# A change to a kernel

A Trainium2 kernel in raw Bass. Each change is traced through the code before it is run; then its result is given, and at the end why.

## The inputs

From the reference program:

~~~python
D_MODEL = 1024
BATCH = 1
SEQ = 512
DEPTH = 1
DEC_BATCH = 8
DEC_SEQ = 16
PAST_LEN = 512
CHUNK = 64
N_MEM = 256
EPS = 1e-6
GDN_HEADS = 4
GDN_DK = 128
GDN_DV = 128
GDN_CONV = 4
GDN_QK = GDN_HEADS * GDN_DK
GDN_V = GDN_HEADS * GDN_DV
GDN_CONV_DIM = 2 * GDN_QK + GDN_V
SC_DIM = 256
SC_GROUPS = 4
SC_CONV = 3
SB_HEADS = 4
SB_DH = 64
SB_W = SB_HEADS * SB_DH
SB_BLOCK = 128
D_MIX = GDN_V + SC_DIM + SB_W
IN_SIZES = (GDN_QK, GDN_QK, GDN_V, GDN_V, GDN_HEADS, GDN_HEADS,
            SC_DIM, SC_DIM, SC_DIM, SB_W, SB_W, SB_W)
D_IN = 2 * GDN_QK + 2 * GDN_V + 2 * GDN_HEADS + 3 * SC_DIM + 3 * SB_W
MEM_HEADS = 4
MEM_DH = 128
MEM_W = MEM_HEADS * MEM_DH
D_FF = 2816
FFN_CONV = 3
kernel_name = "hybrid_streaming_encoder_step"
F32 = jnp.float32
~~~

The reference program's inputs, by name, type and shape:

~~~text
x_prompt: float32 [1, 512, 1024]
x_sample: float32 [8, 16, 1024]
mem_prompt: float32 [1, 256, 1024]
state_gdn: float32 [1, 8, 4, 128, 128]
cache_gdn_conv: float32 [1, 8, 3, 1536]
cache_sc_conv: float32 [1, 8, 2, 256]
cache_sb_k: float32 [1, 8, 512, 4, 64]
cache_sb_v: float32 [1, 8, 512, 4, 64]
cache_mem_k: float32 [1, 8, 256, 4, 128]
cache_mem_v: float32 [1, 8, 256, 4, 128]
cache_ffn_conv: float32 [1, 8, 2, 2816]
norm_mix_g: float32 [1, 1024]
w_in: float32 [1, 1024, 3592]
gdn_conv_w: float32 [1, 4, 1536]
gdn_A_log: float32 [1, 4]
gdn_dt_bias: float32 [1, 4]
gdn_norm_g: float32 [1, 128]
sc_conv_w: float32 [1, 3, 256]
sc_norm_g: float32 [1, 256]
sb_norm_g: float32 [1, 256]
w_mix_out: float32 [1, 1024, 1024]
norm_mem_g: float32 [1, 1024]
mem_in_norm_g: float32 [1, 1024]
w_mq: float32 [1, 1024, 512]
w_mk: float32 [1, 1024, 512]
w_mv: float32 [1, 1024, 512]
mq_norm_g: float32 [1, 128]
mk_norm_g: float32 [1, 128]
w_mo: float32 [1, 512, 1024]
norm_ffn_g: float32 [1, 1024]
w_gate: float32 [1, 1024, 2816]
w_up: float32 [1, 1024, 2816]
ffn_conv_w: float32 [1, 3, 2816]
w_down: float32 [1, 2816, 1024]
~~~

## The kernel

This version passes the check below. Parts that the changes do not touch are left out, as marked.

~~~python
import concourse.bass as bass
from concourse import mybir
from contextlib import ExitStack
import math
F32 = mybir.dt.float32
F32R = mybir.dt.float32r
ALU = mybir.AluOpType
ACT = mybir.ActivationFunctionType
AX = mybir.AxisListType
P = 128
D_MODEL, SEQ, DEC_BATCH, DEC_SEQ, PAST_LEN = 1024, 512, 8, 16, 512
KD = D_MODEL // P
TOK = SEQ + DEC_BATCH * DEC_SEQ
PT = SEQ // P
NT = TOK // P
HALF = TOK // 2
N_MEM, EPS = 256, 1e-6
HEADS, DK = 4, 128
GDN_DIM = 3 * HEADS * DK
SC_DIM, SB_W, SB_DH = 256, 256, 64
D_IN = 3592
D_FF = 2816
FT = D_FF // P
GAB = 2048
# ... lines 25 to 31 stand in the diff
BLOCK = 64
LM_RING = 12
X_PARTS = 4
SAMPLE_LEVELS = 4
LANE_SIZES = (("w8", 64), ("cacheT", 288), ("cacheS", 32), ("gmk", 128), ("gcw", 48), ("scw", 6), ("gout", 8), ("gmq", 1),
              ("dtb", 4), ("alog", 4))
# ... lines 38 to 43 left out
EARLY = 1152
# ... lines 45 to 50 left out
CQ = R3 + 16 * TOK * 4
KT = CQ + 2 * TOK * 4
YB = KT + 2 * TOK * 4
TILE = 2048
DEEP = 4
# ... lines 56 to 61 left out
def hybrid_step(nc, A, O):
    ctx = ExitStack()
    with ctx:
        at_r5 = [R5]
        def at(name, shape, offset, dt=F32):
            return nc.alloc_sbuf_tensor_at(name, shape, dt, offset=offset)
        def keep(name, shape, dt=F32):
            n = 4
            for s in shape[1:]:
                n *= s
            t = at(name, shape, at_r5[0], dt)
            at_r5[0] += (n + 31) // 32 * 32
            return t
        def sem(name):
            return ctx.enter_context(nc.semaphore(name))
        def spread(ap, axis, shape):
            return ap.unsqueeze(axis).to_broadcast(shape)
# ... lines 79 to 95 left out
        XT = [at(f"XT{n}", [P, HEADS, P], EARLY + TILE * n) for n in range(NT)]
        qkD = [at(f"qkD{n}", [P, HEADS, P], EARLY + TILE * (NT + n) if n < 2 else RF + TILE * (n - 2)) for n in range(NT)]
        LT = [at(f"LT{n}", [P, HEADS, P], R5 + TILE * n) for n in range(NT)]
        BT = TILE // 2
        XTb = [at(f"XTb{n}", [P, HEADS, BLOCK], R0 + TILE * (1, 1, 3, 3, 5)[n] + BT * (n % 2)) for n in range(NT)]
        Xb = [at(f"Xb{n}", [P, HEADS, BLOCK], MEMV - 4096 + BT * n if n < PT else R0 + TILE * 5 + BT) for n in range(NT)]
        lmb = [at(f"lmb{n}", [P, HEADS, BLOCK], MEMV + BT * n if n < PT else CQ + BT * (n - PT)) for n in range(LM_RING)]
        stS = at("stS", [P, DEC_BATCH, HEADS, P], R1 + 20480)
        stP = [at(f"stP{n}", [P, HEADS, P], R1 + 20480 + 16384 + 2048 * n) for n in range(2)]
        mkraw = [at(f"mkraw{n}", [P, 2, 512], R1 + 12288 + 4096 * n if n < 7 else EARLY) for n in range(DEC_BATCH)]
        kmT = [at(f"kmT{n}", [P, HEADS, N_MEM], EARLY + 4096 * n if n < 3 else R5 + 3328 + 4096 * (n - 3) if n < 5
                  else R1 + 4096 * (n - 5)) for n in range(DEC_BATCH)]
# ... lines 108 to 114 stand in the diff
        mxlo = at("mxlo", [P, KD, TOK], R1, F32R)
        sqA = [at(f"sqA{n}", [P, TOK], EARLY + 2560 * n if n < 4 else RF + 2560 * (n - 4) if n < 7 else SLOT[3]) for n in range(8)]
        sumrow = at("sumrow", [P, TOK], EARLY + 4 * 2560)
        qdiag = [at(f"qdiag{n}", [P, HEADS, P], EARLY + TILE * n) for n in range(2)]
# ... lines 119 to 126 left out
        cq = at("cq", [P, 2, TOK], CQ)
# ... lines 128 to 135 left out
        mrow = [at(f"mrow{n}", [P, D_MODEL], CQ + 4096 * n) for n in range(2)]
# ... lines 137 to 150 left out
        pz = [at(f"pz{n}", [P, HEADS, 2, P], RF + 2 * TILE * n) for n in range(2)]
# ... lines 152 to 157 left out
        v1, v2, v3 = [at(f"v{n + 1}", [P, HALF], (RF + 3 * TILE, R0 + 12288, R0 + 13568)[n]) for n in range(3)]
        lead_hi, lead_lo = [at(f"lead_{n}", [P, LEAD, TOK], R0 + LEAD * TOK * 4 * i, F32R) for i, n in enumerate(("hi", "lo"))]
        first_hi, first_lo = [at(f"first_{n}", [P, FIRST, TOK], EARLY + FIRST * TOK * 4 * i, F32R) for i, n in enumerate(("hi", "lo"))]
        ckv = keep("ckv", [P, NT, 512])
        yc = keep("yc", [P, 2, TOK])
        scC = at("scC", [P, 2, TOK], at_r5[0] - 2 * TOK * 4)
        w8pad = at("w8pad", [P, KD, 32], MEMV)
        memkT = keep("memkT", [P, HEADS, N_MEM])
        assert at_r5[0] == MEMV
        memv = keep("memv", [P, 2, 512])
        at_cb = at_r5[0]
        cb = [keep(f"cb{n}", [P, 672]) for n in range(2)]
        LTb = [at(f"LTb{n}", [P, HEADS, BLOCK], at_cb + BT * n) for n in range(NT)]
        smp_v, smp_kb, smp_kd = [at(f"smp_{n}", [P, HEADS, P], o) for n, o in
                                 (("v", at_cb), ("kb", at_cb + 2688), ("kd", RF + 3 * TILE))]
        xn3 = [at(f"xn3{n}", [P, D_MODEL], at_r5[0] - 2 * 2688 - 4096 * (2 - n)) for n in range(2)]
        junk3 = at("junk3", [P, D_MODEL], at_r5[0] - 2 * 2688)
        ident = keep("ident", [P, P])
        ones = keep("ones", [P, P])
        uptri = keep("uptri", [P, P])
        up16 = keep("up16", [P, P])
        same16 = keep("same16", [P, P])
        same64 = keep("same64", [P, P])
        lmask = keep("lmask", [P, LEVELS, P])
# ... lines 182 to 191 left out
        bident = keep("bident", [P, BLOCK])
        newm = keep("newm", [P, 224])
        newi = keep("newi", [P, 224])
        own8 = keep("own8", [P, DEC_BATCH])
        add4 = keep("add4", [P, 8])
        lanes = keep("lanes", [P, LANES])
        epsc = keep("epsc", [P, 1])
        nA = keep("nA", [P, HEADS])
# ... lines 200 to 204 left out
        gmk, gcw, scw = lane("gmk", DK), lane("gcw", 12, 4), lane("scw", 2, 3)
        gout, gmq, dtb, alog = lane("gout", 8), lane("gmq", 1), lane("dtb", HEADS), lane("alog", HEADS)
        stat = keep("stat", [P, 3, 40])
        gains = keep("gains", [P, 2, KD])
# ... lines 209 to 221 stand in the diff
        etot = keep("etot", [P, NT, HEADS])
        etotS = keep("etotS", [P, HEADS, DEC_BATCH])
        cst = keep("cst", [P, 12, 27])
        scst = keep("scst", [P, 2, 18])
# ... lines 226 to 230 left out
        bank = [ctx.enter_context(nc.psum_tensor(f"bank{b}", [P, 512], F32)) for b in range(8)]
        bank_full = [sem(f"bank_full{b}") for b in range(8)]
        bank_free = [sem(f"bank_free{b}") for b in range(8)]
        w_loaded = [sem(f"w_loaded{n}") for n in range(3)]
        s = {n: sem(n) for n in (
# ... lines 236 to 242 stand in the diff
            "max_ready", "prob_ready", "om_hi", "qz_ready", "ffn_conv", "ffn_silu", "ahi_ready",
            "alo_ready", "out_sb", "out_mk", "out_mv", "out_rows", "out_frows", "out_pstate", "out_sstate",
            "quarters", "s_raw", "s_hi", "s_lo", *[f"t{n}_{k}" for n in ("raw", "hi", "lo") for k in ("gate", "up")],
            "rows_kept", "rows_back", "tap_ready", "out_y", "dve_chain", "act_chain", "pool_chain")}
        def flat(t):
            return t[:, :, :].rearrange("p a b -> p (a b)")
        def quad(b):
            return bank[b][:, :].rearrange("p (a b) -> p a b", a=4)
# ... lines 251 to 263 left out
        def half64(g):
            return slice(BLOCK * g, BLOCK * g + BLOCK)
        def packed(b):
            return bank[b][:, 0:HEADS * BLOCK].rearrange("p (a b) -> p a b", a=HEADS)
        def tri(i):
# ... lines 269 to 274 stand in the diff
        use = {}
        rings = {"all": tuple(range(8)), "main": (0, 1, 2, 3, 4, 5), "long": (6, 7), "bulk": (0, 1, 2), "woven": (3, 4, 5), "few": (0, 1), "cq": (5, 7, 0, 1), "out": (0, 1, 2, 3, 4), "sums": (5, 6, 7), "tail": (5, 6, 7, 0, 1, 2, 3, 4), "gdn": (2, 3, 4, 5, 6, 7)}
# ... lines 277 to 280 left out
        def filled(eng, key):
            b, n = use[key]
            eng.wait_ge(bank_full[b], n)
            return b
        def evacuated(eng, key):
            b, n = use[key]
            eng.wait_ge(bank_free[b], n)
# ... lines 288 to 293 left out
        def lo_cut(eng, i):
            mine = sum(on_dve(j) == on_dve(i) for j in range(i + 1))
# ... lines 296 to 342 left out
        GN = (4, 5, 6, 7, 0, 1, 2, 3)
# ... lines 344 to 359 left out
        def _(pe):
            T = nc.tensor
            def take(key, long=False, at=None):
                at = "long" if long else at or ring[0]
                b = rings[at][ring_at[at] % len(rings[at])]
                ring_at[at] += 1
                turns[b] += 1
                use[key] = (b, turns[b])
                if turns[b] > 1:
                    pe.wait_ge(bank_free[b], turns[b] - 1)
                return b
            def done(ins, key):
                ins.then_inc(bank_full[use[key][0]], 1)
# ... lines 373 to 611 left out
            for h in range(2):
                b = take(("gates", h))
                hs = slice(h * HALF, (h + 1) * HALF)
# ... lines 615 to 618 left out
                done(ins, ("gates", h))
            def turn_gates():
                evacuated(pe, ("gates", 0))
                evacuated(pe, ("gates", 1))
                pe.wait_ge(s["add4_ready"], 1)
                b = take(("gates", 2))
                for t in range(NT):
                    ins = T.matmul(bank[b][:, 8 * t:8 * t + 8], gT[:, t * P:(t + 1) * P], add4[:, :], start=True, stop=True)
                done(ins, ("gates", 2))
            def turn_keys():
                for t in range(NT):
                    evacuated(pe, ("ck", 0, t))
                for hp in range(2):
                    for g, ts in enumerate(((0, 1, 2, 3), (4,))):
                        b = take(("kT", hp, g))
                        for j, t in enumerate(ts):
                            ins = T.transpose(bank[b][:, j * P:(j + 1) * P], ckv[:, t, hp * P:(hp + 1) * P], ident[:, :])
                        done(ins, ("kT", hp, g))
            def square_sums():
                pe.wait_ge(s["consts"], 1)
                bs = [take(("l2", h)) for h in range(2)]
                for part in range(2):
                    pe.wait_ge(s["sq_ready"], 4 * part + 4)
                    for h in range(2):
                        for g in range(HEADS):
                            ins = T.matmul(bank[bs[h]][32 * g:32 * g + 32, 0:HALF], pick[:, 32 - part:64 - part],
                                           sqA[4 * part + g][:, h * HALF:(h + 1) * HALF], start=(part == 0), stop=(part == 1))
                        if part == 1:
                            done(ins, ("l2", h))
            def norm_columns():
# ... lines 649 to 651 left out
                for t in range(NT):
                    ins = T.matmul(bank[b][:, 8 * t:8 * t + 8], sumrow[:, t * P:(t + 1) * P],
                                   ident[:, :].rearrange("p (g r) -> p g r", r=32)[:, :, 0:2], start=True, stop=True)
                done(ins, ("norms", 0))
            ring[0] = "woven"
            for u, (name, i, c, h) in enumerate(UNITS):
# ... lines 658 to 676 left out
                if valued is not None:
                    values(valued)
# ... lines 679 to 694 stand in the diff
                    b = take((name, i))
                    for h in range(HEADS):
# ... lines 697 to 709 stand in the diff
                    fill()
                else:
                    key_products(0)
                if i + 1 < NT:
# ... lines 714 to 720 stand in the diff
                if n < len(LM_ORDER):
                    l, i = LM_ORDER[n]
# ... lines 723 to 742 left out
            def turn_vk(i):
                tt = slice(i * P, (i + 1) * P)
                for name, f0 in (("Vt", 8), ("Kt", 4)):
                    b = take((name, i))
                    for h in range(HEADS):
                        ins = T.transpose(bank[b][:, h * P:(h + 1) * P], qkvz[:, f0 + h, tt], ident[:, :])
# ... lines 749 to 756 left out
            for i in range(PT):
                evacuated(pe, ("dX", LEVELS - 2, i))
                b = take(("X", LEVELS - 2, i))
                for h in range(HEADS):
                    ins = T.transpose(packed(b)[upper, h, :], XT[i][upper, h, upper], ident[upper, upper])
                done(ins, ("X", LEVELS - 2, i))
            turn_vk(0)
            for i in range(PT):
                evacuated(pe, ("X", LEVELS - 2, i))
                b = take(("Y", LEVELS - 1, i))
                for h in range(HEADS):
                    ins = T.matmul(packed(b)[lower, h, :], LT[i][upper, h, lower], Xb[i][upper, h, :], start=True, stop=True)
# ... lines 769 to 1237 left out
        def _(pool):
            G = nc.gpsimd
            chain = [0]
            def link(ins):
                chain[0] += 1
                ins.then_inc(s["pool_chain"], 1)
                pool.wait_ge(s["pool_chain"], chain[0])
# ... lines 1245 to 1247 left out
            G.memset(ones[:, :], 1.0).then_inc(s["ones_ready"], 1)
# ... lines 1249 to 1259 left out
            G.tensor_tensor(add4[:, :], add4[:, :], ident[:, 96:104], ALU.add).then_inc(s["add4_ready"], 1)
# ... lines 1261 to 1272 left out
            for t, v in ((newm, 0.0), (own8, 1.0), (same16, 1.0)):
                G.memset(t[:, :], v)
            link(G.memset(same64[:, :], 1.0))
            sel(out=uptri[:, :], in_=ones[:, :], compare_op=ALU.is_ge, fill=0.0, base=0, pattern=[[1, P]],
# ... lines 1277 to 1280 left out
            s16 = same16[:, :].rearrange("p (a b) -> p a b", a=DEC_BATCH)
# ... lines 1282 to 1293 left out
            G.tensor_copy(lmask[:, 0, :], ident[:, :])
            for l in range(1, LEVELS):
                m = 1 << l
                v = lmask[:, l, :].rearrange("p (a b) -> p a b", b=m)
                u = uptri[:, :].rearrange("p (a b) -> p a b", b=m)
# ... lines 1299 to 1301 left out
            link(G.tensor_copy(up16[:, :], lmask[:, 4, :]))
            for l in range(LEVELS):
                up = lmask[:, l + 1, :] if l < LEVELS - 1 else uptri[:, :]
                link(G.tensor_tensor(lmask[:, l, :], up, lmask[:, l, :], ALU.subtract))
            link(G.tensor_copy(lmask[lower, 0:LEVELS - 1, upper], lmask[lower, 0:LEVELS - 1, lower]))
            link(G.tensor_copy(bident[upper, :], ident[upper, upper]))
            link(G.tensor_copy(bident[lower, :], ident[lower, lower]))
            link(G.tensor_tensor(newi[:, 0:P], same16[:, :], up16[:, :], ALU.subtract))
            for q in range(1, 8):
                link(G.tensor_tensor(newi[:, 0:16], newi[:, 0:16], newi[:, 16 * q:16 * q + 16], ALU.add))
            link(G.tensor_copy(newm[0:64, 96:112], newi[0:64, 0:16]))
            link(G.tensor_copy(newm[64:P, 112:128], newi[64:P, 0:16]))
            G.tensor_scalar(newi[:, :], newm[:, :], -1.0, 1.0, ALU.mult, ALU.add).then_inc(s["consts"], 1)
            past = [n for n in range(NI) if not is_sample(n)]
            for n in past:
                evacuated(pool, ("z", n, 0))
                for t, v in ((att_a, 0.0), (att_m, 1.0)):
                    own = t[n % DEEP][:, 512:640]
                    ins = sel(out=own, in_=own, compare_op=ALU.is_ge, fill=v, base=-1, pattern=[[-1, P]], channel_multiplier=1)
                ins.then_inc(s["past_ready"], 1)
            def decays(i):
                pool.wait_ge(s["dt_ready"], i + 1)
                if i >= 2:
                    pool.wait_ge(s["lt_ready"], i - 1)
                G.tensor_tensor(scr[8 + i % 2][:, :, :], scr[4 + i % 2][:, :, :],
                                spread(tri(i)[:, :], 1, [P, HEADS, P]), ALU.mult).then_inc(s["dtu_ready"], 1)
            def level_mask(n):
                l, i = LM_ORDER[n]
                if n >= LM_RING:
# ... lines 1331 to 1359 stand in the diff
                level_mask(n)
                if n == 15:
# ... lines 1362 to 1370 left out
            for h in range(HEADS):
                if h >= 2:
                    filled(pool, ("dSs", h - 2, 1))
                G.tensor_tensor(vmask[h % 2][:, :, :], spread(smp_vn[:, h, :], 1, [P, DEC_BATCH, P]),
                                spread(own8[:, :], 2, [P, DEC_BATCH, P]), ALU.mult).then_inc(s["vm_ready"], 1)
            for n, f in enumerate(GN):
# ... lines 1377 to 1379 left out
                G.tensor_tensor(mxlo[:, f, :], mixed(f), mxhi[:, f, :].bitcast(F32), ALU.subtract)\
# ... lines 1381 to 1388 left out
            for k in range(2):
                G.tensor_tensor(xq[0, k][:, :, :], quarter(hhi, 0, k).bitcast(F32), quarter(hlo, 0, k).bitcast(F32), ALU.add)\
                    .then_inc(s["quarters"], 1)
            def weight_sums(kind, j):
# ... lines 1393 to 1396 left out
                G.tensor_tensor(t[:, 0], corner(w, 0, 1), corner(w, 0, 0), ALU.subtract)
                G.tensor_tensor(corner(w, 0, 1), corner(w, 1, 1), corner(w, 0, 1), ALU.subtract).then_inc(s["traw_" + kind], 1)
                pool.wait_ge(s["traw_" + kind], 2 * seventh(kind, j) - 1)
                link(G.tensor_tensor(t[:, 1], corner(w, 1, 1), t[:, 0], ALU.subtract))
                G.tensor_tensor(t[:, 2], corner(w, 1, 0), t[:, 1], ALU.subtract).then_inc(s["traw_" + kind], 1)
# ... lines 1402 to 1406 left out
        def _(act_e):
# ... lines 1408 to 1410 left out
            def link(ins):
                chain[0] += 1
                ins.then_inc(s["act_chain"], 1)
                e.wait_ge(s["act_chain"], chain[0])
# ... lines 1415 to 1427 left out
            def rstd(col, n=1, width=D_MODEL, sem="rstd_ready"):
                link(V(stat[:, 1, col:col + n], stat[:, 0, col:col + n], ACT.Ln, bias=epsc[:, :], scale=1.0 / width))
                V(stat[:, 2, col:col + n], stat[:, 1, col:col + n], ACT.Exp, scale=-0.5).then_inc(s[sem], 1)
# ... lines 1431 to 1438 left out
            def token_hi(p):
                e.wait_ge(s[f"x_loaded{p}"], 16)
                for k in (2 * p, 2 * p + 1):
                    V(xhi[:, k, :], xT[:, k, :], ACT.Copy, scale=gains[:, 0, k:k + 1]).then_inc(s["xhi_ready"], 1)
# ... lines 1443 to 1463 left out
            V(rx[:, :], rx[:, :], ACT.Exp, scale=-0.5).then_inc(s["rx_ready"], 1)
# ... lines 1465 to 1470 left out
            for t in range(NT):
                b = filled(e, ("ck", 0, t))
                V(ckv[:, t, :], bank[b][:, :], ACT.Copy, scale=rcol[:, t:t + 1]).then_inc(bank_free[b], 1)
# ... lines 1474 to 1499 left out
            scale = SB_DH ** -0.5
            def sb_in(n):
# ... lines 1502 to 1509 left out
                for g, (c0, c1) in enumerate(((640 - w, 640),) if kind == "p" else ((0, 512), (512, 640))):
# ... lines 1511 to 1513 left out
                    V(att_m[n % DEEP][:, c0:c1], z, ACT.Sigmoid, scale=-scale).then_inc(bank_free[b], 1)
# ... lines 1515 to 1548 left out
            def samples_to_yc():
                b = filled(e, ("oc", 2))
                for h2 in range(2):
                    r = slice(64 * h2, 64 * h2 + 64)
# ... lines 1553 to 1597 left out
            to_yc(1)
            e.preload_act_table_set(LN_EXP)
            def decay_source(i):
# ... lines 1601 to 1616 stand in the diff
            z_out(1)
            e.wait_ge(s["gates"], 1)
# ... lines 1619 to 1625 stand in the diff
                e.wait_ge(s["lt_ready"], i + 1)
                for g in range(2):
# ... lines 1628 to 1647 stand in the diff
                if i >= 1:
                    blocks_out(i - 1)
                if i == 3:
# ... lines 1651 to 1667 left out
            for i in range(PT):
                b = filled(e, ("Y", LEVELS - 1, i))
                V(Xb[i][lower, :, :], packed(b)[lower, :, :], ACT.Copy, scale=-1.0).then_inc(bank_free[b], 1)
# ... lines 1671 to 1674 left out
            def w_part(i):
                b = filled(e, ("wT", i))
                if i < PT:
                    ins = V(scr[6 + i % 2][:, :, :], quad(b), ACT.Copy, scale=-1.0)
                else:
                    for n in range(2):
                        ins = V(apart(apart_w[:, n, :, :], n), apart(quad(b), n), ACT.Copy, scale=-1.0)
                ins.then_inc(bank_free[b], 1)
            def vn_part(i):
                b = filled(e, ("vn", i))
                V((smp_vn if i == PT else scr[8 + i % 2])[:, :, :], quad(b), ACT.Copy).then_inc(bank_free[b], 1)
            def o_part(i):
                b = filled(e, ("o", i) if i < PT else ("oT", 0))
                V(qkvz[:, 0:HEADS, i * P:(i + 1) * P], quad(b), ACT.Copy).then_inc(bank_free[b], 1)
            def group_rms(n):
                if n >= 2:
                    e.wait_ge(s["y_ready"], n - 1)
                for h in range(2):
                    b = filled(e, ("gn", n, h))
                    V(rG[n % 2][:, h * HALF:(h + 1) * HALF], bank[b][:, 0:HALF], ACT.Ln, bias=epsc[:, :],
                      scale=1.0 / (DK if GN[n] < 4 else SB_DH)).then_inc(bank_free[b], 1)
                evacuated(e, ("gn", n, 1))
                V(rG[n % 2][:, :], rG[n % 2][:, :], ACT.Exp, scale=-0.5).then_inc(s["rf_ready"], 1)
# ... lines 1698 to 1703 left out
            for i in range(PT):
# ... lines 1705 to 1711 left out
                elif i == 1:
                    b = filled(e, ("o", PT))
                    V(smp_o[:, :, :], quad(b), ACT.Copy).then_inc(bank_free[b], 1)
# ... lines 1715 to 1747 left out
            for t in range(2):
# ... lines 1749 to 1753 left out
                rstd(17 + 4 * t, HEADS, DK, sem="mk_rstd")
# ... lines 1755 to 1763 left out
            for t in range(2):
                b = filled(e, ("memkT", t))
                V(memkT[:, :, t * P:(t + 1) * P], quad(b), ACT.Copy).then_inc(bank_free[b], 1)
# ... lines 1767 to 1773 left out
            V(qscale[:, 1], qscale[:, 0], ACT.Exp, scale=-0.5).then_inc(s["qroot_ready"], 1)
            cut_hi(B_MO[0][0])
            def soft(i):
# ... lines 1777 to 1779 left out
                for h in range(HEADS):
                    b = filled(e, ("ms", i, h // 2)) if h % 2 == 0 else b
                    ins = V(probs[i % 2][:, h, :], bank[b][:, (h % 2) * N_MEM:(h % 2 + 1) * N_MEM], ACT.Exp,
                            bias=mstat[:, 1, i, h:h + 1], scale=qscale[:, 0, i, h:h + 1], accum_out=mstat[:, 2, i, h:h + 1])
# ... lines 1784 to 1792 left out
            def om_part(i):
                b = filled(e, ("om", i))
                V(omhi[:, :, i * P:(i + 1) * P], quad(b), ACT.Copy).then_inc(s["om_hi"], 1)
# ... lines 1796 to 1821 left out
            V(oms[:, :, :], quad(b), ACT.Copy).then_inc(bank_free[b], 1)
# ... lines 1823 to 1841 left out
            def first_tap(ct):
# ... lines 1843 to 1849 left out
                V(out[:, SEQ:TOK].rearrange("p (b t) -> p b t", b=DEC_BATCH), conv_s(t)[:, :, first:first + DEC_SEQ],
                  ACT.Copy, scale=w).then_inc(s["tap_ready"], 1)
# ... lines 1852 to 1905 left out
        def _(dve):
            V = nc.vector
            chain = [0]
            def link(ins):
                chain[0] += 1
                ins.then_inc(s["dve_chain"], 1)
                dve.wait_ge(s["dve_chain"], chain[0])
# ... lines 1913 to 1932 left out
            def hidden_lo(k):
                dve.wait_ge(s["hhi_ready"], k + 1)
                V.tensor_tensor(hlo[:, k, :], xT[:, k, :], hhi[:, k, :].bitcast(F32), ALU.subtract).then_inc(s["hlo_ready"], 1)
            def token_lo(k):
                dve.wait_ge(s["xhi_ready"], k + 1)
                V.scalar_tensor_tensor(out=xlo[:, k, :], in0=xT[:, k, :], scalar=gains[:, 0, k:k + 1],
                                       in1=xhi[:, k, :].bitcast(F32), op0=ALU.mult, op1=ALU.subtract).then_inc(s["xlo_ready"], 1)
# ... lines 1940 to 1992 left out
            def conv(t, out, w, taps, state, npads, taken=None):
                first = PAD + 1 - taps
                ts, os = conv_s(t), out[:, SEQ:TOK].rearrange("p (b t) -> p b t", b=DEC_BATCH)
# ... lines 1996 to 2002 left out
                for k in range(1 if taken else 0, taps):
# ... lines 2004 to 2007 left out
                    else:
                        V.scalar_tensor_tensor(out=out[:, 0:SEQ], in0=a, scalar=w[:, k:k + 1], in1=out[:, 0:SEQ],
                                               op0=ALU.mult, op1=ALU.add)
                        ins = V.scalar_tensor_tensor(out=os, in0=bb, scalar=w[:, k:k + 1], in1=os,
                                                     op0=ALU.mult, op1=ALU.add)
# ... lines 2013 to 2046 left out
            def gate_yb(c, h):
                b = filled(dve, ("sB", c, h))
                hs = slice(h * HALF, (h + 1) * HALF)
                V.tensor_tensor(yb[:, c, hs], yb[:, c, hs], bank[b][:, 0:HALF], ALU.mult).then_inc(bank_free[b], 1)
            def weights(n):
                kind, x, i = SB_ITEMS[n]
                w = (i + 1) * P if kind == "p" else 640
                if kind == "p":
                    dve.wait_ge(s["past_ready"], sum(not is_sample(j) for j in range(n + 1)))
# ... lines 2056 to 2065 left out
                mr = m[:, 640 - w:640][:, ::-1]
                link(V.tensor_tensor_scan(mr, mr, ones[:, 0:1].to_broadcast([P, w]), 1.0, ALU.mult, ALU.mult))
                V.tensor_tensor(a[:, 640 - w:640], a[:, 640 - w:640], m[:, 641 - w:641], ALU.mult)\
# ... lines 2069 to 2090 stand in the diff
                    cut_lo(i + 1)
                if u == 1:
# ... lines 2093 to 2099 stand in the diff
                elif h == 1 and ct >= 0:
                    gdn_conv(ct)
                if u in EVENT_AT and EVENT_AT[u] < NI:
                    weights(EVENT_AT[u])
                if h == 1 and ct >= 1:
                    silu(ct - 1)
            cut_lo(B_Z[1])
            silu(11)
# ... lines 2108 to 2129 stand in the diff
                for h in range(HEADS):
                    ins = V.tensor_scalar(scr[4 + i % 2][:, h, :], bank[b][:, h * P:(h + 1) * P], gcs[:, i, 0, h:h + 1], RMAX,
                                          ALU.subtract, ALU.min)
                ins.then_inc(s["dif_ready"], 1)
            def turn_blocks(i, first=True):
# ... lines 2135 to 2147 stand in the diff
                V.tensor_tensor(qkD[i][:, :, :], quad(b), d, ALU.mult).then_inc(bank_free[b], 1)
                b = filled(dve, ("kk", i))
# ... lines 2150 to 2158 stand in the diff
                if i == 3:
                    cut_lo(B_SB)
                if i >= 1:
                    turn_blocks(i - 1)
            def vk_part(i):
                b = filled(dve, ("Vt", i))
# ... lines 2165 to 2171 stand in the diff
                    .then_inc(s["kd_ready"], 1)
                V.tensor_tensor(slots[2][:, :, :], quad(b), spread(kdec[:, i, :], 2, [P, HEADS, P]), ALU.mult)\
                    .then_inc(bank_free[b], 1)
            for n, (l, i) in enumerate(LM_ORDER):
# ... lines 2176 to 2182 left out
                if l < last_level(i):
                    V.tensor_tensor(XTb[i][:, :, :], XTb[i][:, :, :], packed(b), ALU.subtract).then_inc(bank_free[b], 1)
# ... lines 2185 to 2187 left out
                dve.wait_ge(s["xt_zero"], 1)
                for g in range(2):
# ... lines 2190 to 2195 stand in the diff
            vk_part(0)
            for i in range(PT):
# ... lines 2198 to 2212 left out
            def sample_state(h):
                for g in range(2):
                    b = filled(dve, ("dSs", h, g))
                    for j in range(4):
                        bt = 4 * g + j
                        ins = V.scalar_tensor_tensor(out=stS[:, bt, h, :], in0=stS[:, bt, h, :], scalar=etotS[:, h, bt:bt + 1],
                                                     in1=bank[b][:, j * P:(j + 1) * P], op0=ALU.mult, op1=ALU.add)
# ... lines 2220 to 2226 left out
            for i in range(PT):
                b = filled(dve, ("dS", i))
                if i == 0:
                    V.tensor_copy(stP[0][:, :, :], quad(b)).then_inc(bank_free[b], 1)
                else:
                    for h in range(HEADS):
                        ins = V.scalar_tensor_tensor(out=stP[i % 2][:, h, :], in0=stP[(i - 1) % 2][:, h, :], scalar=etot[:, i, h:h + 1],
                                                     in1=bank[b][:, h * P:(h + 1) * P], op0=ALU.mult, op1=ALU.add)
# ... lines 2235 to 2257 left out
            def add_res(name, half, t):
                b = filled(dve, (name, half, t))
                c = slice(512 * half, 512 * half + 512)
                V.tensor_tensor(xres[:, t, c], xres[:, t, c], bank[b][:, :], ALU.add).then_inc(bank_free[b], 1)
# ... lines 2262 to 2323 left out
            def om_part(i):
# ... lines 2325 to 2327 left out
                V.tensor_tensor(omlo[:, :, c], quad(b), omhi[:, :, c].bitcast(F32), ALU.subtract).then_inc(bank_free[b], 1)
# ... lines 2329 to 2338 left out
            V.tensor_scalar(qscale[:, 0], qscale[:, 1], DK ** -0.5, None, ALU.mult).then_inc(s["qscale_ready"], 1)
# ... lines 2340 to 2384 left out
            def act_lo(n):
# ... lines 2386 to 2388 left out
                V.tensor_tensor(lo, act[:, k, :], hi.bitcast(F32), ALU.subtract).then_inc(s["alo_ready"], 1)
            def token_sums():
# ... lines 2391 to 2403 left out
                V.tensor_tensor(raw[3], x(0, 1), raw[1], ALU.subtract).then_inc(s["s_raw"], 4)
# ... lines 2405 to 2409 left out
            def weight_sums(kind, j):
# ... lines 2411 to 2417 left out
                V.tensor_tensor(corner(w, 0, 1), corner(w, 1, 1), corner(w, 0, 1), ALU.subtract).then_inc(s["traw_" + kind], 1)
                dve.wait_ge(s["traw_" + kind], 2 * seventh(kind, j) - 1)
                link(V.tensor_tensor(t[:, 1], corner(w, 1, 1), t[:, 0], ALU.subtract))
                V.tensor_tensor(t[:, 2], corner(w, 1, 0), t[:, 1], ALU.subtract).then_inc(s["traw_" + kind], 1)
# ... lines 2422 to 2586 left out
~~~

## The check

Each version is built for the chip and then run in the instruction-level simulator with its race detector on. The run must end, and the outputs must be finite and agree with the reference within bounds. A version can fail by a data race, a semaphore race, a deadlock, NaN or inf, wrong values, a read of memory that it has not written, or a refusal by the build. The simulator fills memory that was never written with NaN and refuses most reads of bytes that still belong to an earlier tile.

## Change 1, to the kernel above

~~~diff
--- before.py
+++ after.py
@@ -25,7 +25,7 @@
 SCOL = GAB + 2 * HEADS
 CKCOL = SCOL + 3 * SC_DIM + SB_W
 PAD = 3
-RMAX = 14.0
+RMAX = 60.0
 RING = 6
 BLK = 2048
 LEVELS = 7
@@ -108,7 +108,7 @@
         vmask = [at(f"vmask{n}", [P, DEC_BATCH, P], R5 + 4096 * n) for n in range(2)]
         apart_q, apart_w = [at("apart_q", [P, 2, HEADS, P], R1), at("apart_w", [P, 2, HEADS, P], R1 + 2 * TILE)]
         smp_vn, smp_o = [at(f"smp{n}", [P, HEADS, P], R1 + TILE * (4 + n)) for n in range(2)]
-        rsrc = [[at(f"rsrc{n}{m}", [P, HEADS, P], CQ + TILE * (2 * n + m)) for m in range(2)] for n in range(2)]
+        rsrc = [at(f"rsrc{n}", [P, HEADS, P], CQ + TILE * n) for n in range(2)]
         sqG = [at(f"sqG{n}", [P, TOK], CQ + TOK * 4 * n) for n in range(2)]
         rG = [at(f"rG{n}", [P, TOK], KT + TOK * 4 * n) for n in range(2)]
         mxhi = at("mxhi", [P, KD, TOK], R3 + 4 * TOK * 4, F32R)
@@ -209,13 +209,13 @@
         mstat = keep("mstat", [P, 4, NT, HEADS])
         qscale = keep("qscale", [P, 2, NT, HEADS])
         gba = keep("gba", [P, NT, 8])
-        beta = keep("beta", [P, NT, HEADS])
         gdec = keep("gdec", [P, NT, HEADS])
-        gtmp = keep("gtmp", [P, 4, NT, HEADS])
+        gsoft = keep("gsoft", [P, 2, NT, 8])
         gcs = keep("gcs", [P, NT, 4, HEADS])
         lnr = keep("lnr", [P, NT, HEADS, 2])
         pick = keep("pick", [P, 64])
-        ratio = keep("ratio", [P, NT, HEADS])
+        lnc = keep("lnc", [P, NT, HEADS])
+        vscale = keep("vscale", [P, NT, HEADS])
         gown = keep("gown", [P, HEADS, DEC_BATCH])
         kdec = keep("kdec", [P, NT, HEADS])
         bege = keep("bege", [P, NT, HEADS])
@@ -236,7 +236,7 @@
             "eps_ready", "ident_ready", "consts", "small_loaded", "gains_loaded", "w_first", "w_first_lo", *[f"x_loaded{n}" for n in range(X_PARTS)], "ones_ready", "xhi_ready", "xlo_ready", "sqx_ready", "sqs_ready", "rx_ready",
             "hf_ready", "hhi_ready", "hlo_ready", "mrow_loaded", "memT_loaded", "mem_hi", "mem_lo", "mk_rstd", "pz_ready", "rstd_ready", "xn_ready", "h_hi_ready",
             "w_hi_ready", "w_lo_ready", "w_lo_dve", "w8_ready", "add4_ready", "kstep", "conv_done", "cq_zeros", "sig_ready", "silu_done", "sq_ready",
-            "l2_ready", "ratio_act", "ratio_ready", "decay_row", "decay_src", "beta_src", "gates", "gates_act", "dif_ready", "dt_ready", "dtu_ready", "small_exp",
+            "l2_ready", "decay_row", "decay_src", "gates", "gates_act", "dif_ready", "dt_ready", "dtu_ready", "small_exp",
             "lt_ready", "xt0_ready", "xb_ready", "xt_zero", "lb_ready", "lm_ready", "kd_ready", *[f"v_cache_loaded{n}" for n in range(DEC_BATCH)],
             *[f"k_cache_loaded{n}" for n in range(DEC_BATCH)], "yb_ready", "apart_zero", "apart_ready", "A_ready", "q_blocks", "past_ready", "st_loaded", "vm_ready", "sqf_ready", "rf_ready", "y_ready",
             "yhi_ready", "ylo_ready", "xres_loaded", "gm_loaded", "f_loaded", "qroot_ready", "qscale_ready",
@@ -269,6 +269,9 @@
             return uptri if i < PT else up16
         def mixed(f):
             return qkvz[:, f, :] if f < 4 else yb[:, f - 4, :] if f < 6 else yc[:, f - 6, :]
+        def gcol(b, part):
+            c, n = {"sum": (0, 16), "all": (16, 16), "sum16": (32, 4), "all16": (36, 4), "own": (40, 32)}[part]
+            return bank[b][:, c:c + n]
         def at_banks(n):
             return 1 if SB_ITEMS[n][0] == "p" else 2
         turns = [0] * 8
@@ -679,16 +682,18 @@
                 if scored is not None:
                     scores(scored)
             ring[0] = "gdn"
+            def decay_columns():
+                b = take(("gcol", 0))
+                of_tiles = gdec[:, 0:PT, :].rearrange("p t h -> p (t h)")
+                T.matmul(gcol(b, "sum"), uptri[:, :], of_tiles, start=True, stop=True)
+                T.matmul(gcol(b, "all"), ones[:, :], of_tiles, start=True, stop=True)
+                T.matmul(gcol(b, "own"), ones[:, :], flat(gown), start=True, stop=True)
+                T.matmul(gcol(b, "sum16"), up16[:, :], gdec[:, PT, :], start=True, stop=True)
+                done(T.matmul(gcol(b, "all16"), same16[:, :], gdec[:, PT, :], start=True, stop=True), ("gcol", 0))
             def decay_rows(i):
-                b = take(("gcol", i))
-                T.matmul(bank[b][:, 0:4], (uptri if i < PT else up16)[:, :], gdec[:, i, :], start=True, stop=True)
-                if i == PT:
-                    T.matmul(bank[b][:, 8:8 + HEADS * DEC_BATCH], ones[:, :], flat(gown), start=True, stop=True)
-                done(T.matmul(bank[b][:, 4:8], (ones if i < PT else same16)[:, :], gdec[:, i, :],
-                              start=True, stop=True), ("gcol", i))
                 pe.wait_ge(s["decay_src"], i + 1)
                 b = take(("grow", i))
-                done(T.matmul(bank[b][:, :], ones[:, :], flat(rsrc[i % 2][0]), start=True, stop=True), ("grow", i))
+                done(T.matmul(bank[b][:, :], ones[:, :], flat(rsrc[i % 2]), start=True, stop=True), ("grow", i))
             def key_products(i):
                 tt = slice(i * P, (i + 1) * P)
                 for name, f0 in (("kk", 4), ("qk", 0)):
@@ -697,13 +702,10 @@
                         ins = T.matmul(bank[b][:, h * P:(h + 1) * P], qkvz[:, 4 + h, tt], qkvz[:, f0 + h, tt],
                                        start=True, stop=True)
                     done(ins, (name, i))
-            def beta_rows(i):
-                pe.wait_ge(s["beta_src"], i + 1)
-                b = take(("brow", i))
-                done(T.matmul(bank[b][:, :], ones[:, :], flat(rsrc[i % 2][1]), start=True, stop=True), ("brow", i))
             for n in range(4):
                 fill()
             pe.wait_ge(s["gates"], 1)
+            decay_columns()
             decay_rows(0)
             for i in range(NT):
                 if i > 0:
@@ -714,7 +716,6 @@
                     decay_rows(i + 1)
                 if i > 0:
                     key_products(i)
-                beta_rows(i)
             pe.wait_ge(s["silu_done"], 12)
             def level_products(n):
                 y = dx = None
@@ -1331,29 +1332,19 @@
                     filled(pool, ("Y",) + LM_ORDER[n - LM_RING])
                 G.tensor_tensor(lmb[n % LM_RING][:, :, :], LTb[i][:, :, :], spread(lmask[:, l, upper], 1, [P, HEADS, BLOCK]),
                                 ALU.mult).then_inc(s["lm_ready"], 1)
-            def beta_source(i):
-                if i >= 2:
-                    filled(pool, ("brow", i - 2))
-                G.tensor_tensor(rsrc[i % 2][1][:, :, :], spread(ident[:, :], 1, [P, HEADS, P]),
-                                spread(ratio[:, i, :], 2, [P, HEADS, P]), ALU.mult).then_inc(s["beta_src"], 1)
-            pool.wait_ge(s["ratio_ready"], 1)
             filled(pool, ("z", NI - 1, 0))
-            beta_source(0)
-            beta_source(1)
             decays(0)
             for i in range(NT):
                 if i + 1 < NT:
                     decays(i + 1)
                 else:
-                    filled(pool, ("brow", PT))
+                    filled(pool, ("grow", PT))
                     for n in range(PT, PT + 2):
                         level_mask(n)
                 pool.wait_ge(s["lb_ready"], i + 1)
                 link(G.tensor_tensor(XTb[i][:, :, :], LTb[i][:, :, :], spread(lmask[:, 0, upper], 1, [P, HEADS, BLOCK]), ALU.mult))
                 G.tensor_tensor(XTb[i][:, :, :], spread(bident[:, :], 1, [P, HEADS, BLOCK]), XTb[i][:, :, :], ALU.subtract)\
                     .then_inc(s["xt0_ready"], 1)
-                if i + 2 < NT:
-                    beta_source(i + 2)
                 if i < PT:
                     level_mask(i)
             for n in range(PT + 2, len(LM_ORDER)):
@@ -1601,16 +1592,15 @@
                 if i >= 2:
                     filled(e, ("grow", i - 2))
                 for h in range(HEADS):
-                    V(rsrc[i % 2][0][:, h, :], tri(i)[:, :], ACT.Copy, scale=gdec[:, i, h:h + 1])
+                    V(rsrc[i % 2][:, h, :], tri(i)[:, :], ACT.Copy, scale=gdec[:, i, h:h + 1])
                 for h in range(HEADS):
                     ins = V(qdiag[i % 2][:, h, :], ident[:, :], ACT.Copy, scale=lnr[:, i, h, 0:1])
                 ins.then_inc(s["decay_row"], 1)
             evacuated(e, ("gates", 2))
             e.wait_ge(s["gates_act"], 1)
-            V(gtmp[:, 0], gba[:, :, 0:4], ACT.Exp, scale=-1.0)
-            link(V(gtmp[:, 1], gtmp[:, 3], ACT.Abs))
-            link(V(gtmp[:, 1], gtmp[:, 1], ACT.Exp, scale=-1.0))
-            V(gtmp[:, 1], gtmp[:, 1], ACT.Ln, bias=ones[:, 0:1])
+            link(V(gsoft[:, 0], gba[:, :, :], ACT.Abs))
+            link(V(gsoft[:, 0], gsoft[:, 0], ACT.Exp, scale=-1.0))
+            V(gsoft[:, 0], gsoft[:, 0], ACT.Ln, bias=ones[:, 0:1])
             V(nA[:, :], alog[:, :], ACT.Exp).then_inc(s["gates_act"], 1)
             b = filled(e, ("norms", 0))
             V(lnr[:, :, :, :].rearrange("p t h e -> p (t h e)"), bank[b][:, 0:8 * NT], ACT.Ln, bias=epsc[:, :]).then_inc(bank_free[b], 1)
@@ -1619,7 +1609,7 @@
             filled(e, ("z", NI - 1, 0))
             e.wait_ge(s["l2_ready"], 1)
             decay_source(0)
-            V(ratio[:, :, :], ratio[:, :, :], ACT.Exp, scale=-0.5).then_inc(s["ratio_act"], 1)
+            V(vscale[:, :, :], vscale[:, :, :], ACT.Exp)
             decay_source(1)
             z_out(2)
             def blocks_out(i):
@@ -1628,20 +1618,17 @@
                     ins = V(LTb[i][half64(g), :, :], LT[i][half64(g), :, half64(g)], ACT.Copy)
                 ins.then_inc(s["lb_ready"], 1)
             for i in range(NT):
-                evacuated(e, ("gcol", i))
-                V(kdec[:, i, :], gcs[:, i, 2, :], ACT.Exp)
-                V(bege[:, i, :], gcs[:, i, 3, :], ACT.Exp)
-                if i < PT:
-                    ins = V(etot[:, i, :], gcs[:, i, 1, :], ACT.Exp)
-                else:
-                    ins = V(etotS[:, :, :], etotS[:, :, :], ACT.Exp)
-                ins.then_inc(s["small_exp"], 1)
                 e.wait_ge(s["dif_ready"], i + 1)
                 V(scr[4 + i % 2][:, :, :], scr[4 + i % 2][:, :, :], ACT.Exp).then_inc(s["dt_ready"], 1)
                 if i >= 2:
                     e.wait_ge(s["lt_ready"], i - 1)
                 b = filled(e, ("grow", i))
                 V(scr[6 + i % 2][:, :, :], quad(b), ACT.Exp).then_inc(bank_free[b], 1)
+                if i == 1:
+                    V(kdec[:, :, :], gcs[:, :, 2, :], ACT.Exp)
+                    V(bege[:, :, :], gcs[:, :, 3, :], ACT.Exp)
+                    V(etot[:, 0:PT, :], gcs[:, 0:PT, 1, :], ACT.Exp)
+                    V(etotS[:, :, :], etotS[:, :, :], ACT.Exp).then_inc(s["small_exp"], 1)
                 if i + 2 < NT:
                     decay_source(i + 2)
                 z_out(3 + i)
@@ -2069,22 +2056,25 @@
                     .then_inc(s["A_ready"], 1)
             def beta_decay():
                 dve.wait_ge(s["gates_act"], 2)
-                link(V.tensor_scalar(gtmp[:, 0], gtmp[:, 0], 1.0, None, ALU.add))
-                V.reciprocal(beta[:, :, :], gtmp[:, 0])
-                link(V.tensor_scalar(gtmp[:, 2], gtmp[:, 3], 0.0, None, ALU.max))
-                link(V.tensor_tensor(gtmp[:, 2], gtmp[:, 2], gtmp[:, 1], ALU.add))
-                link(V.scalar_tensor_tensor(out=gdec[:, :, :], in0=gtmp[:, 2], scalar=-1.0,
+                link(V.tensor_scalar(gsoft[:, 1], gba[:, :, :], 0.0, None, ALU.max))
+                link(V.tensor_tensor(gsoft[:, 1], gsoft[:, 1], gsoft[:, 0], ALU.add))
+                link(V.scalar_tensor_tensor(out=gdec[:, :, :], in0=gsoft[:, 1, :, 4:8], scalar=-1.0,
                                             in1=spread(nA[:, :], 1, [P, NT, HEADS]), op0=ALU.mult, op1=ALU.mult))
                 V.tensor_tensor(gown[:, :, :], spread(gdec[:, PT, :], 2, [P, HEADS, DEC_BATCH]),
                                 spread(own8[:, :], 1, [P, HEADS, DEC_BATCH]), ALU.mult).then_inc(s["gates"], 1)
             def log_norms():
                 evacuated(dve, ("norms", 0))
-                link(V.tensor_tensor(ratio[:, :, :], lnr[:, :, :, 1], lnr[:, :, :, 0], ALU.subtract))
                 V.tensor_scalar(lnr[:, :, :, 0], lnr[:, :, :, 0], -0.5, -0.5 * math.log(DK), ALU.mult, ALU.add)
-                V.tensor_scalar(lnr[:, :, :, 1], lnr[:, :, :, 1], -0.5, None, ALU.mult).then_inc(s["l2_ready"], 1)
+                link(V.tensor_scalar(lnr[:, :, :, 1], lnr[:, :, :, 1], -0.5, None, ALU.mult))
+                link(V.tensor_tensor(vscale[:, :, :], lnr[:, :, :, 0], lnr[:, :, :, 1], ALU.subtract))
+                ins = V.tensor_tensor(lnc[:, :, :], lnr[:, :, :, 1], gsoft[:, 1, :, 0:4], ALU.subtract)
+                ins.then_inc(s["l2_ready"], 1)
+                dve.wait_ge(s["l2_ready"], 1)
+                link(V.tensor_tensor(lnc[:, :, :], lnc[:, :, :], vscale[:, :, :], ALU.subtract))
             def query_norm(i):
                 dve.wait_ge(s["decay_row"], i + 1)
-                V.tensor_tensor(rsrc[i % 2][0][:, :, :], rsrc[i % 2][0][:, :, :], qdiag[i % 2][:, :, :], ALU.add)                    .then_inc(s["decay_src"], 1)
+                V.tensor_tensor(rsrc[i % 2][:, :, :], rsrc[i % 2][:, :, :], qdiag[i % 2][:, :, :], ALU.add)\
+                    .then_inc(s["decay_src"], 1)
             for u, (name, i, c, h) in enumerate(UNITS):
                 ct = (u - 8) // 2
                 if c == 0 and h == 0:
@@ -2093,7 +2083,8 @@
                     b = filled(dve, ("gates", 2))
                     V.tensor_copy(flat(gba), bank[b][:, 0:8 * NT]).then_inc(bank_free[b], 1)
                     evacuated(dve, ("gates", 2))
-                    V.tensor_tensor(gtmp[:, 3], gba[:, :, 4:8], spread(dtb[:, :], 1, [P, NT, HEADS]), ALU.add)\
+                    V.tensor_scalar(gba[:, :, 0:4], gba[:, :, 0:4], -1.0, None, ALU.mult)
+                    V.tensor_tensor(gba[:, :, 4:8], gba[:, :, 4:8], spread(dtb[:, :], 1, [P, NT, HEADS]), ALU.add)\
                         .then_inc(s["gates_act"], 1)
                 if h == 1 and name == "sx":
                     short_conv(c)
@@ -2108,22 +2099,20 @@
             beta_decay()
             log_norms()
             query_norm(0)
-            dve.wait_ge(s["ratio_act"], 1)
-            V.scalar_tensor_tensor(out=ratio[:, :, :], in0=ratio[:, :, :], scalar=DK ** 0.5, in1=beta[:, :, :],
-                                   op0=ALU.mult, op1=ALU.mult).then_inc(s["ratio_ready"], 1)
             query_norm(1)
             dve.wait_ge(s["out_sb"], 64)
             passed(dve, ("av", NI - 1))
+            def decay_columns():
+                b = filled(dve, ("gcol", 0))
+                for part, ts in (("", slice(0, PT)), ("16", slice(PT, NT))):
+                    upto, total = [gcol(b, n + part).rearrange("p (t h) -> p t h", h=HEADS) for n in ("sum", "all")]
+                    V.tensor_tensor(gcs[:, ts, 0, :], upto, lnc[:, ts, :], ALU.subtract)
+                    V.tensor_tensor(gcs[:, ts, 3, :], upto, lnr[:, ts, :, 0], ALU.add)
+                    ins = V.tensor_copy(gcs[:, ts, 1, :], total)
+                link(ins)
+                V.tensor_copy(flat(etotS), gcol(b, "own"))
+                V.tensor_tensor(gcs[:, :, 2, :], gcs[:, :, 1, :], gcs[:, :, 0, :], ALU.subtract).then_inc(bank_free[b], 1)
             def decay_part(i):
-                b = filled(dve, ("gcol", i))
-                link(V.tensor_tensor(gcs[:, i, 0, :], bank[b][:, 0:4], lnr[:, i, :, 1], ALU.subtract))
-                V.tensor_tensor(gcs[:, i, 3, :], bank[b][:, 0:4], lnr[:, i, :, 1], ALU.add)
-                V.tensor_tensor(gcs[:, i, 2, :], bank[b][:, 4:8], gcs[:, i, 0, :], ALU.subtract)
-                if i < PT:
-                    ins = V.tensor_copy(gcs[:, i, 1, :], bank[b][:, 4:8])
-                else:
-                    ins = V.tensor_copy(flat(etotS), bank[b][:, 8:8 + HEADS * DEC_BATCH])
-                ins.then_inc(bank_free[b], 1)
                 b = filled(dve, ("grow", i))
                 if i >= 2:
                     dve.wait_ge(s["dtu_ready"], i - 1)
@@ -2135,13 +2124,12 @@
                 if first:
                     dve.wait_ge(s["xt0_ready"], i + 1)
                 V.transpose(flat(Xb[i]), flat(XTb[i])).then_inc(s["xb_ready"], 1)
+            decay_columns()
             decay_part(0)
             for i in range(NT):
                 tt = slice(i * P, (i + 1) * P)
                 if i + 1 < NT:
                     decay_part(i + 1)
-                dve.wait_ge(s["small_exp"], i + 1)
-                V.tensor_tensor(bege[:, i, :], bege[:, i, :], beta[:, i, :], ALU.mult)
                 dve.wait_ge(s["dtu_ready"], i + 1)
                 d = scr[8 + i % 2][:, :, :]
                 b = filled(dve, ("qk", i))
@@ -2150,9 +2138,6 @@
                 V.tensor_tensor(LT[i][:, :, :], quad(b), d, ALU.mult).then_inc(bank_free[b], 1)
                 if i + 2 < NT:
                     query_norm(i + 2)
-                evacuated(dve, ("kk", i))
-                b = filled(dve, ("brow", i))
-                V.tensor_tensor(LT[i][:, :, :], LT[i][:, :, :], quad(b), ALU.mult).then_inc(bank_free[b], 1)
                 evacuated(dve, ("grow", i))
                 er = scr[6 + i % 2]
                 V.tensor_tensor(qkvz[:, 0:HEADS, tt], qkvz[:, 0:HEADS, tt], er[:, :, :], ALU.mult).then_inc(s["lt_ready"], 1)
@@ -2165,7 +2150,7 @@
                 slots = (smp_v, smp_kb, smp_kd) if i == PT else (scr[i % 2], scr[2 + i % 2], scr[4 + i % 2])
                 if 2 <= i < PT:
                     filled(dve, ("dS", i - 2))
-                V.tensor_tensor(slots[0][:, :, :], quad(b), spread(beta[:, i, :], 2, [P, HEADS, P]), ALU.mult)\
+                V.tensor_tensor(slots[0][:, :, :], quad(b), spread(vscale[:, i, :], 2, [P, HEADS, P]), ALU.mult)\
                     .then_inc(bank_free[b], 1)
                 b = filled(dve, ("Kt", i))
                 V.tensor_tensor(slots[1][:, :, :], quad(b), spread(bege[:, i, :], 2, [P, HEADS, P]), ALU.mult)\
@@ -2190,6 +2175,7 @@
                     ins = V.tensor_tensor(XT[i][half64(g), :, half64(g)], XTb[i][half64(g), :, :], packed(b)[half64(g), :, :],
                                           ALU.subtract)
                 ins.then_inc(bank_free[b], 1)
+            dve.wait_ge(s["small_exp"], 1)
             vk_part(PT)
             gate_yb(1, 0)
             gate_yb(1, 1)
~~~

### Trace

1. Hunks in order.
- `RMAX` goes from 14.0 to 60.0.
- `rsrc` drops from 2x2 tiles to two, at CQ and CQ+2048.
- `beta`, `gtmp` and `ratio` leave. `gsoft` [P,2,NT,8], `lnc` and `vscale` arrive.
- Semaphores `ratio_act`, `ratio_ready` and `beta_src` leave.
- `gcol(b, part)` names columns 0:72 of one bank.
- PE: one `decay_columns` replaces five `gcol` groups, and `beta_rows` goes.
- Pool: `beta_source` and its waits go; the guard becomes `filled(pool, ("grow", PT))`.
- ACT: softplus over all eight gate columns, Exp of `vscale` in place, and the small exps done once at `i == 1`.
- DVE: new `beta_decay` and `log_norms`, one `decay_columns`, no `brow` product, `vscale` in `vk_part`, and a single `small_exp` wait.

2. Space. Removed: 5*4*4 = 80 bytes for `beta`, 4*80 = 320 for `gtmp`, 80 for `ratio`, in total 480. Added: 2*5*8*4 = 320 for `gsoft`, then 80 and 80, in total 480. With rounding to 32 bytes, 80 takes 96 on both sides, so the totals match. `assert at_r5[0] == MEMV` stands before these tiles anyway.

3. Is the algebra still that of the reference? Write rk and rq for the norm factors (rq including DK^-0.5). `lnr[...,0]` becomes ln rq, `lnr[...,1]` becomes ln rk, and `vscale` starts as ln(rq/rk). `gsoft[:,1,:,0:4]` is softplus(-b), which is -ln beta. So `lnc` = ln rk + ln beta - ln(rq/rk) = ln(beta*rk²/rq).
The decay is now exp(Gj - Gi)*rq_j*beta_i*rk_i²/rq_i for both `qk` and `kk`. That is the old system with unknowns rescaled by c = beta*rk/rq. The right sides then need rq/rk on V (exp of `vscale`), rq*e^G on K (`gcs` row 3 now adds `lnr[...,0]`) and e^(total-G)*beta*rk²/rq for `kdec` (total minus `gcs` row 0). All three appear, so the values are consistent.

4. Can the larger `RMAX` overflow? exp(60) is about 1e26, finite in fp32, and the Pool multiply by `tri(i)` zeroes the noncausal entries. No inf arises at that point.

5. The gate inputs. DVE copies `gba`, then `evacuated(dve, ("gates", 2))` waits, then columns 0:4 are negated and 4:8 get `dtb`, with `gates_act` on the second. The two touch disjoint columns and ACT waits for `gates_act` 1. ACT links Abs and Exp, then issues Ln, and `nA` raises `gates_act` to 2. DVE waits for 2 before reading `gsoft[:, 0]`. The ScalarE queue is strict FIFO, as in the passing order of Ln and `nA`.

6. `decay_columns` on PE: five matmuls with start=True write columns 0:16, 16:32, 40:72, 32:36 and 36:40 of one bank. The Trainium skill's PSUM page says that `first_mm` clears the written-bits of the bank and not its data, so groups that never accumulate survive one another. `gown` and `gdec` come before `gates` 1, which PE waits for.
On DVE, `filled(dve, ("gcol", 0))` precedes the reads. Each op has at most one PSUM input, and the bank is released by the last op, which reads only `gcs`, after the in-order PSUM readers.

7. Now `log_norms` and the in-place Exp. DVE issues, after `vscale` is linked:
`ins = V.tensor_tensor(lnc[:, :, :], lnr[:, :, :, 1], gsoft[:, 1, :, 0:4], ALU.subtract)`
`ins.then_inc(s["l2_ready"], 1)`
`dve.wait_ge(s["l2_ready"], 1)`
`link(V.tensor_tensor(lnc[:, :, :], lnc[:, :, :], vscale[:, :, :], ALU.subtract))`.
So the second subtraction, which reads `vscale`, is issued after `l2_ready` has reached 1 and is covered by no increment that ACT has waited on.
ACT: `e.wait_ge(s["l2_ready"], 1)`, `decay_source(0)`, then `V(vscale[:, :, :], vscale[:, :, :], ACT.Exp)`. Does anything in between hold ACT until the DVE read is over?

8. `decay_source(0)` is fully printed. Its only wait is `if i >= 2: filled(e, ("grow", i - 2))`, which is skipped for i = 0. It issues four copies from `gdec` and four from `lnr`, increments `decay_row`, and ends. The waits before it (`gates`, the last `z` bank, `l2_ready`) are all met by events no later than the first `lnc` op.
The link on the second subtraction goes to `dve_chain`, on which ACT does not wait here. The next DVE signal that would cover the read, `decay_src` from `query_norm(0)`, goes to PE.
Both engines are released by the same value of `l2_ready`: DVE to read `vscale`, ACT to overwrite it eight activations later. Timing favours DVE, but the architecture page says that engines are independent and synchronize only through semaphores. Eight activations are elapsed time, not an order. This is a write against a read of the same 80 bytes per partition with no ordering edge. If ACT came first, `lnc` would subtract rq/rk instead of its logarithm.

9. Does the reverse direction add an edge, with DVE finishing before something ACT needs? ACT's first later wait on DVE is `dif_ready` in the loop, after the Exp was issued. It closes nothing.

10. Remaining places. The small exps at i = 1 follow `dif_ready` 2, which DVE raises after `decay_columns`, so `gcs` and `etotS` are written. DVE waits for `small_exp` 1 before `vk_part(PT)`, and `vk_part(0)` stands later still. `vscale` as exponent is covered by that wait too, since its Exp is earlier on ACT.
Pool's `filled(pool, ("grow", PT))` orders `lmb` at CQ after the PE read of `rsrc[0]`. `rsrc[1]` was read by grow 3, earlier on PE. `beta_src` and the `brow` keys have no waiter left in the printed lines.

11. Weighing. The algebra, space, banks and other moved signals hold in the printed lines. The one fault is `vscale`: `l2_ready` is raised one instruction before DVE's last read of the logarithm, while ACT replaces it in place on that same value. The missing order exists on every schedule, so the race detector is expected to report it, although the numbers would probably come out right. The forecast is a data race.

Verdict before the run: it fails with a data race (chance of passing: 8 in 100).

### Result

The version failed with a data race.

~~~text
RaceCondition: Single-core race (core 0)
WRITE(vscale_301) without proper synchronization with prior op READ(vscale_301) which is DVE instruction #285, but this WRITE is only synchronized with DVE instructions through #284.
Prior Instruction I-9907 : DVE TensorTensor wait:S[l2_ready]>=1 out=[dt.float32@lnc_300_set:[[20, 128], [1, 20]]] in=[dt.float32@lnc_300_set:[[20, 128], [1, 20]], dt.float32@vscale_301_set:[[20, 128], [1, 20]]] op=AluOpType.subtract  update:S[dve_chain]++1
Current Instruction I-8241 : ACT Activation out=[dt.float32@vscale_301_set:[[20, 128], [1, 20]]] in=[dt.float32@vscale_301_set:[[20, 128], [1, 20]], 0, 1, 0] func=ActivationFunctionType.Exp 
~~~

## Trying a fix

Step 7 found this fault. I-9907 is the second `lnc` subtraction, DVE #285; its printed wait is on `l2_ready`. I-8241 is ACT's in-place Exp, ordered only through #284, the first subtraction. The repair must raise `l2_ready` on #285, linking #284.

~~~diff
--- before.py
+++ after.py
@@ -2068,8 +2068,8 @@
                 link(V.tensor_scalar(lnr[:, :, :, 1], lnr[:, :, :, 1], -0.5, None, ALU.mult))
                 link(V.tensor_tensor(vscale[:, :, :], lnr[:, :, :, 0], lnr[:, :, :, 1], ALU.subtract))
-                ins = V.tensor_tensor(lnc[:, :, :], lnr[:, :, :, 1], gsoft[:, 1, :, 0:4], ALU.subtract)
+                link(V.tensor_tensor(lnc[:, :, :], lnr[:, :, :, 1], gsoft[:, 1, :, 0:4], ALU.subtract))
+                ins = V.tensor_tensor(lnc[:, :, :], lnc[:, :, :], vscale[:, :, :], ALU.subtract)
                 ins.then_inc(s["l2_ready"], 1)
                 dve.wait_ge(s["l2_ready"], 1)
-                link(V.tensor_tensor(lnc[:, :, :], lnc[:, :, :], vscale[:, :, :], ALU.subtract))
             def query_norm(i):
                 dve.wait_ge(s["decay_row"], i + 1)
~~~

ACT's Exp now waits for the subtraction that reads `vscale`. The link orders the two writes of `lnc`, and the remaining wait on `l2_ready` makes `lnc` complete before `decay_columns` reads it. `l2_ready` still rises once, and no tile moves. DVE waits on nothing from ACT between the two, so no cycle arises. The remaining risk is a fault later in the run that the race hid, above all wrong values from the rescaled system; the algebra in step 3 checks out. Chance of passing: 88 in 100.

The patched version passed the check.

The run confirms that the patched order passes the simulator's check; the patched version was not run on a chip. The patch cures the fault and undoes no part of the change. It also makes `decay_source(0)`, which reads neither `lnc` nor `vscale`, wait for the second subtraction. The repair need not take this form, as the try said it must: a separate semaphore raised on #285 and waited on by ACT right before the Exp would set the same order, but it was not run. No other printed place shows the same slip. The other hunks passed together, so none is proven alone.

## Why change 1 failed

The deciding rule comes from the Trainium skill's architecture page: engines run in parallel and synchronize only through semaphores. The hazard therefore exists on a chip too; the eight activations ahead of the Exp set no order, and no chip run is shown. Before the change, `l2_ready` came after DVE's linked write of `ratio`, and DVE read `ratio` again only after `dve.wait_ge(s["ratio_act"], 1)`.

The trace in hindsight. The trace's forecast was right, by the right cause. Step 7 found the early `l2_ready`; step 8 decided it by showing that nothing in `decay_source(0)` holds ACT.

Step 9 calls `dif_ready` ACT's first later wait on DVE, but `z_out(2)` stands before it and its body is left out. Any wait there comes after the Exp was issued, so the conclusion of the step does not depend on it.

The patched version leaves the algebra of step 3, the bank use of step 6 and the single `small_exp` of step 10 untouched. Its pass bears them out together in the simulator. Some code of each engine is left out, so what step 10 says of remaining waiters reaches only as far as the printed lines.

To carry over. When one engine overwrites what another engine reads, in place or not, check that a semaphore the writer waits on is raised by the last instruction that reads the old value, or by something ordered after that instruction has ended, and not only by an instruction issued before it.
